# A change to a kernel

A Trainium2 kernel in raw Bass. Each change is traced through the code before it is run; then its result is given, and at the end why.

## The inputs

From the reference program:

~~~python
D_MODEL = 2048
BATCH = 1
SEQ = 256
DEPTH = 2
N_MIXERS = 3
EPS = 1e-6
SB_HEADS = 16
SB_HEAD_DIM = D_MODEL // SB_HEADS
SB_BLOCK = 128
GM_WIDTH = D_MODEL
GM_GROUPS = 16
GM_GROUP_DIM = GM_WIDTH // GM_GROUPS
GM_CHUNK = 128
RET_HEADS = 8
RET_QK_DIM = D_MODEL // RET_HEADS
RET_V_DIM = 2 * D_MODEL // RET_HEADS
RET_CHUNK = 128
ROPE_BASE = 10000.0
D_FF = -(-8 * D_MODEL // (3 * 256)) * 256
kernel_name = "hybrid_sb_gmlp_retention_trunk"
_drawn_inputs = setup_inputs
def setup_inputs(seed: int = 0) -> dict:
    key = jax.random.key(seed)
    ks = jax.random.split(key, 20)
    D, f32 = D_MODEL, jnp.float32
    n_sb = len(range(0, DEPTH, N_MIXERS))
    n_gm = len(range(1, DEPTH, N_MIXERS))
    n_ret = len(range(2, DEPTH, N_MIXERS))
    def w(k, shape, fan_in):
        return jax.random.normal(k, shape, f32) * (fan_in ** -0.5)
    def gain(k, shape):
        return 1.0 + 0.02 * jax.random.normal(k, shape, f32)
    return {
        "x": jax.random.normal(ks[0], (BATCH, SEQ, D), f32),
        "sb_norm": gain(ks[1], (n_sb, D)),
        "sb_w_qkv": w(ks[2], (n_sb, D, 3 * D), D),
        "sb_w_o": w(ks[3], (n_sb, D, D), D),
        "gm_norm": gain(ks[4], (n_gm, D)),
        "gm_w_in": w(ks[5], (n_gm, D, 2 * GM_WIDTH), D),
        "gm_v_norm": gain(ks[6], (n_gm, GM_WIDTH)),
        "gm_w_s": w(ks[7], (n_gm, GM_GROUPS, GM_CHUNK, GM_CHUNK), GM_CHUNK),
        "gm_b_s": 1.0 + 0.1 * jax.random.normal(ks[8], (n_gm, GM_GROUPS, GM_CHUNK), f32),
        "gm_w_o": w(ks[9], (n_gm, GM_WIDTH, D), GM_WIDTH),
        "ret_norm": gain(ks[10], (n_ret, D)),
        "ret_w_qkvg": w(ks[11], (n_ret, D, 6 * D), D),
        "ret_gn": gain(ks[12], (n_ret, 2 * D)),
        "ret_w_o": w(ks[13], (n_ret, 2 * D, D), 2 * D),
        "ffn_norm": gain(ks[14], (DEPTH, D)),
        "ffn_w_gate_up": w(ks[15], (DEPTH, D, 2 * D_FF), D),
        "ffn_w_down": w(ks[16], (DEPTH, D_FF, D), D_FF),
        "final_norm": gain(ks[17], (D,)),
    }
def setup_inputs(seed=0):
    import zlib
    import numpy as np
    out = dict(_drawn_inputs(seed))
    spreads = {}
    factors = {'sb_norm': 3.363,
     'gm_norm': 4.231,
     'gm_v_norm': 24.365,
     'ffn_norm': 3.083,
     'final_norm': 7.972,
     'gm_b_s': 2.741}
    for name, (base, spread) in spreads.items():
        noise = np.random.default_rng([zlib.crc32(name.encode()), seed]).standard_normal(out[name].shape)
        drawn = base * np.exp(spread * noise) if base else spread * noise
        out[name] = __import__('jax').numpy.asarray(drawn.astype(out[name].dtype))
    for name, factor in factors.items():
        out[name] = (out[name] * factor).astype(out[name].dtype)
    return out
~~~

## The kernel

This version passes the check below. Parts that the changes do not touch are left out, as marked.

~~~python
import concourse.bass as bass
from concourse import mybir
from contextlib import ExitStack
def hybrid_trunk(nc, x, sb_norm, sb_w_qkv, sb_w_o, gm_norm, gm_w_in, gm_v_norm, gm_w_s, gm_b_s, gm_w_o,
                 ffn_norm, ffn_w_gate_up, ffn_w_down, final_norm, out):
    f32 = mybir.dt.float32
    f32r = mybir.dt.float32r
    bf16 = mybir.dt.bfloat16
    ALU = mybir.AluOpType
    ACT = mybir.ActivationFunctionType
    AX = mybir.AxisListType
    P = 128
    Q = 32
    S, D = x.shape
    RT = S // P
    F = ffn_w_down.shape[1]
    CH = 512
    KD = D // P
    KF = F // P
    ND = D // CH
    NF = F // CH
    TC = CH // P
    HEADS, DH = 16, D // 16
    HG = TC
    EPS = 1e-6
    SB_SCALE = float(DH) ** -0.5
    RING = 4
    LEAD = 3
    KP = 2
    PD = KD // KP
    PF = KF // KP
    assert PD % RING == 0 and 2 * PF % RING == 0
    AT_QKV = 0
    AT_SBO = AT_QKV + 3 * ND * PD
    AT_UP = [AT_SBO + ND * PD, 0]
    AT_DOWN = [AT_UP[0] + 2 * NF * PD, 0]
    AT_GMI = AT_DOWN[0] + ND * PF
    AT_GMO = AT_GMI + 2 * ND * PD
    AT_UP[1] = AT_GMO + ND * PD
    AT_DOWN[1] = AT_UP[1] + 2 * NF * PD
    PIECES = AT_DOWN[1] + ND * PF
    SBO_PAIR = [(c, p) for ps in (range(PD - TC // KP), range(PD - TC // KP, PD)) for c in range(2) for p in ps]
    def half(v):
        return v % 2
    ctx = ExitStack()
    with ctx:
        def sb(name, shape, dt=f32):
            return ctx.enter_context(nc.sbuf_tensor(name, shape, dt))
        def sem(name):
            return ctx.enter_context(nc.semaphore(name))
        h = sb("h", [P, RT, D])
        xT = sb("xT", [P, KD, 2, S], f32r)
        xT_hi, xT_lo = xT[:, :, 0], xT[:, :, 1]
        raw = sb("raw", [P, RING, KP, CH])
        w_hi = sb("w_hi", [P, RING, KP, CH], f32r)
        w_lo = sb("w_lo", [P, RING, KP, CH], f32r)
# ... lines 57 to 64 left out
        cols = sb("cols", [P, 5 * KD])
# ... lines 66 to 77 left out
        HB = KF * S * 4
        def at(name, offset, shape, dt=f32):
            return nc.alloc_sbuf_tensor_at(name, shape, dt, offset=R0 + offset)
# ... lines 81 to 83 left out
        FREE = KD * S * 4
        CB = RT * CH * 4
# ... lines 86 to 93 left out
        ZW = 3 * P
        ZB = ZW * 4
# ... lines 96 to 103 left out
        ws_raw = at("ws_raw", FREE, [P, KD, P])
        u_s = at("u_s", FREE + KD * P * 4, [P, RT, CH])
        ws_cur = at("ws_cur", FREE + KD * P * 4 + CB, [P, TC, P])
        acc = ctx.enter_context(nc.psum_tensor("acc", [P, 2 * RT * CH], f32))
        tp = [ctx.enter_context(nc.psum_tensor(f"tp{i}", [P, TC * S], f32)) for i in range(2)]
        raw_loaded = [sem(f"raw_loaded{i}") for i in range(RING)]
        hi_ready, lo_ready, used = sem("hi_ready"), sem("lo_ready"), sem("used")
        consts_filled, consts_ready = sem("consts_filled"), sem("consts_ready")
        first_loaded, rows_loaded = sem("first_loaded"), sem("rows_loaded")
        rows_turned, cols_ready = sem("rows_turned"), sem("cols_ready")
        x_loaded = [sem(f"x_loaded{c}") for c in range(ND)]
        x0_rest_loaded, w0_half_loaded = sem("x0_rest_loaded"), sem("w0_half_loaded")
        w0_half_hi, w0_half_lo, warm_filled = sem("w0_half_hi"), sem("w0_half_lo"), sem("warm_filled")
        n_turned = [sem(f"n{m}_turned") for m in range(4)]
        n_hi = [sem(f"n{m}_hi") for m in range(4)]
        n_lo = [sem(f"n{m}_lo") for m in range(4)]
        n_sq = [sem(f"n{m}_sq") for m in range(5)]
        n_step, n_total, n_rstd = ({m: sem(f"n{m}_{what}") for m in (0, 1, 2, 3, 5)}
                                   for what in ("step", "total", "rstd"))
        q_out, k_out, v_high, v_out = sem("q_out"), sem("k_out"), sem("v_high"), sem("v_out")
        qk_turned, qkT_high, qkT_ready = sem("qk_turned"), sem("qkT_high"), sem("qkT_ready")
        z_ready, sig_ready = sem("z_ready"), sem("sig_ready")
        scan_ready, prod_ready, prob_ready = sem("scan_ready"), sem("prod_ready"), sem("prob_ready")
        pT_turned, pT_high, pT_ready = sem("pT_turned"), sem("pT_high"), sem("pT_ready")
        o_ready, o_hi, o_lo = sem("o_ready"), sem("o_hi"), sem("o_lo")
# ... lines 129 to 144 left out
        block = ctx.enter_context(nc.Block())
        def fills(base, it, per, p):
            return base // RING + it * (per // RING) + p // RING + 1
        def acc_at(chunk, rt):
            return acc[:, bass.ds(half(chunk) * (RT * CH) + rt * CH, CH)]
        def acc_both(chunk):
            return acc[:, bass.ds(half(chunk) * (RT * CH), RT * CH)].rearrange("p (r n) -> p r n", r=RT)
        def tile(t, k):
            return t[:, bass.ds(k, 1), :].rearrange("p k t -> p (k t)")
        @block.sync
        def _(sp):
            def load_x(cs, done):
                sp.dma_start(h[:, :, cs], x[:, cs].rearrange("(r p) n -> p r n", p=P)).then_inc(done, 16)
            def load(base, it, per, p, src, k0):
                if not (base == 0 and isinstance(it, int) and it == 0 and p < RING):
                    sp.wait_ge(lo_ready, base + it * per + p - RING + 1)
                sp.dma_start(raw[:, p % RING], src[:, k0:k0 + KP, :]).then_inc(raw_loaded[p % RING], 16)
            qkv = sb_w_qkv[0].rearrange("(k p) n -> p k n", p=P)
            def qkv_body(j, first):
                for sec in range(3):
                    src = qkv[:, :, bass.ds(j * CH + sec * D, CH)]
                    for p in range(PD):
                        if first and sec == 0 and p == 0:
                            load_x(slice(0, CH // 2), x_loaded[0])
                            sp.dma_start(raw[:, 0, 0:KP // 2], src[:, 0:KP // 2, :]).then_inc(w0_half_loaded, 16)
                            sp.dma_start(raw[:, 0, KP // 2:KP], src[:, KP // 2:KP, :]).then_inc(raw_loaded[0], 16)
                            load_x(slice(CH // 2, CH), x0_rest_loaded)
                            continue
                        if first and sec == 0 and 2 <= p < ND + 1:
                            load_x(slice((p - 1) * CH, p * CH), x_loaded[p - 1])
                        load(AT_QKV, j, 3 * PD, sec * PD + p, src, p * KP)
            def square(base, w, first=0):
                src = w.rearrange("(k p) n -> p k n", p=P)
                with sp.Fori(first, w.shape[1] // CH) as c:
                    for p in range(PD):
                        load(base, c, PD, p, src[:, :, bass.ds(c * CH, CH)], p * KP)
            def ffn(layer):
                up = ffn_w_gate_up[layer].rearrange("(k p) n -> p k n", p=P)
                with sp.Fori(0, NF) as i:
                    for sec in range(2):
                        src = up[:, :, bass.ds(i * CH + sec * F, CH)]
                        for p in range(PD):
                            load(AT_UP[layer], i, 2 * PD, sec * PD + p, src, p * KP)
                down = ffn_w_down[layer].rearrange("(k p) n -> p k n", p=P)
                with sp.Fori(0, ND // 2) as i:
                    for cc in range(2):
                        src = down[:, :, bass.ds(i * (2 * CH) + cc * CH, CH)]
                        for p in range(PF):
                            load(AT_DOWN[layer], i, 2 * PF, cc * PF + p, src, p * KP)
            qkv_body(0, True)
            with sp.Fori(1, ND) as j:
                qkv_body(j, False)
            w_o = sb_w_o[0].rearrange("(k p) n -> p k n", p=P)
            for s, (c, p) in enumerate(SBO_PAIR):
                load(AT_SBO, 0, 2 * PD, s, w_o[:, :, c * CH:(c + 1) * CH], p * KP)
            square(AT_SBO, sb_w_o[0], 2)
            ffn(0)
            w_in = gm_w_in[0].rearrange("(k p) n -> p k n", p=P)
            for sec in range(2):
                with sp.Fori(0, ND) as c:
                    for p in range(PD):
                        load(AT_GMI + sec * ND * PD, c, PD, p, w_in[:, :, bass.ds(c * CH + (1 - sec) * D, CH)], p * KP)
            square(AT_GMO, gm_w_o[0])
            ffn(1)
            o = out.rearrange("(r p) n -> p r n", p=P)
            for done, r, cs in ((out_r0, 0, slice(0, D)), (out_dve, 1, slice(0, D // 2)),
                                (out_act, 1, slice(D // 2, D))):
                sp.wait_ge(done, 1)
                sp.dma_start(o[:, r, cs], h[:, r, cs]).then_inc(stored, 16)
            sp.wait_ge(stored, 16 * 3)
        @block.gpsimd
        def _(pool):
            for t, v in ((ident[:, :], 0.0), (below[:, :], 1.0), (upto[:, :], 1.0), (stop[:, :], 1.0),
                         (minus_half[:, :], -0.5), (left[:, ZW:ZW + 2], 1.0)):
                nc.gpsimd.memset(t, v).then_inc(consts_filled, 1)
            pool.wait_ge(consts_filled, 6)
            def select(t, op, fill, base, pattern, mul):
                return nc.gpsimd.affine_select(out=t, in_=t, compare_op=op, fill=fill, base=base, pattern=pattern,
                                               channel_multiplier=mul)
            select(ident[:, :], ALU.not_equal, 1.0, 0, [[-1, P]], 1).then_inc(consts_ready, 1)
            select(below[:, :], ALU.is_gt, 0.0, 0, [[-1, P]], 1).then_inc(consts_ready, 1)
            select(upto[:, :], ALU.is_ge, 0.0, 0, [[1, P]], -1).then_inc(consts_ready, 1)
            select(stop[:, 0:P], ALU.is_ge, 0.0, 0, [[1, P]], -1).then_inc(consts_ready, 1)
            select(stop[:, P:3 * P], ALU.is_ge, 0.0, -P, [[1, 2 * P]], -1).then_inc(consts_ready, 1)
            for m, src in enumerate((ffn_norm[0], gm_norm[0], ffn_norm[1])):
                nc.gpsimd.dma_start(rows[m * KD:(m + 1) * KD, :],
                                    src.rearrange("(k p) -> k p", p=P)).then_inc(rows_loaded, 16)
            nc.gpsimd.dma_start(rows[3 * KD:4 * KD, :], gm_b_s[0]).then_inc(rows_loaded, 16)
            def power(m):
                pool.wait_ge(n_total[m], 1)
                nc.gpsimd.tensor_tensor(out=rstd[:, m, :], in0=total[:, m, :], in1=minus_half[:, :],
                                        op=ALU.pow).then_inc(n_rstd[m], 1)
            power(0)
            nc.gpsimd.dma_start(gain_bc[:, :], gm_v_norm[0:1, :].to_broadcast([P, D])).then_inc(vgain_loaded, 16)
            power(1)
            pool.wait_ge(used, AT_GMI)
            nc.gpsimd.dma_start(ws_raw[:, :, :], gm_w_s[0].rearrange("g t s -> t g s")).then_inc(ws_loaded, 16)
            power(2)
            power(5)
            pool.wait_ge(vn_ready, RT)
            nc.gpsimd.dma_start(gain_bc[:, :], final_norm[0:1, :].to_broadcast([P, D])).then_inc(fgain_loaded, 16)
            power(3)
            for r in range(RT):
                pool.wait_ge(total_r[r], 1)
                nc.gpsimd.tensor_tensor(out=rstd[:, 4, r:r + 1], in0=total[:, 4, r:r + 1],
                                        in1=minus_half[:, r:r + 1], op=ALU.pow).then_inc(rstd_r[r], 1)
        @block.scalar
        def _(act):
            act.dma_start(rows_first[:, :], sb_norm[0].rearrange("(k p) -> k p", p=P)).then_inc(first_loaded, 16)
            def split(base, it, per, p):
                act.wait_ge(raw_loaded[p % RING], 16 * fills(base, it, per, p))
                if not (base == 0 and isinstance(it, int) and it == 0 and p < RING):
                    act.wait_ge(used, base + it * per + p - RING + 1)
                nc.scalar.activation(w_hi[:, p % RING], raw[:, p % RING], ACT.Copy).then_inc(hi_ready, 1)
            def ahead(base, it, per, p):
                if not (base == AT_DOWN[1] and isinstance(it, int) and base + it * per + p + LEAD >= PIECES):
                    split(base, it, per, p + LEAD)
            def turned_gained(m, c, seen):
                act.wait_ge(n_turned[m], seen)
                for k in range(TC):
                    last = nc.scalar.activation(tile(xT_hi, c * TC + k),
                                                tp[0 if m or half(c) == 0 else 1][:, k * S:(k + 1) * S], ACT.Copy,
                                                scale=cols[:, bass.ds(c * TC + (m * KD + k), 1)])
                last.then_inc(n_hi[m], 1)
            def x_pair_gained(u, seen):
                act.wait_ge(n_turned[0], seen)
                for k in (2 * u, 2 * u + 1):
                    last = nc.scalar.activation(tile(xT_hi, k), tp[half(k // TC)][:, (k % TC) * S:(k % TC + 1) * S],
                                                ACT.Copy, scale=cols[:, k:k + 1])
                last.then_inc(n_hi[0], 1)
            def squares(m, c, src):
                for r in range(RT):
                    last = nc.scalar.activation(junk[:, r], src[:, r], ACT.Square,
                                                accum_out=sumsq[:, m, r, bass.ds(c, 1)])
                last.then_inc(n_sq[m], 1)
            def norm_chunk(m, c):
                turned_gained(m, c, c + 1)
                nc.scalar.activation(h[:, :, bass.ds(c * CH, CH)], res[:, :, :], ACT.Copy)
                squares(m, c, res)
            def q_or_k(j, sec, dst, done, t_end):
                act.wait_ge(used, AT_QKV + j * (3 * PD) + t_end)
                for r in range(RT):
                    last = nc.scalar.activation(dst[:, r], acc_at(j * 3 + sec, r), ACT.Copy, scale=rstd[:, 0, r:r + 1])
                last.then_inc(done, 1)
            def qkT_highs(g, second):
                act.wait_ge(qk_turned, g * 2 + (1 + second))
                dst = kT_hi if second else qT_hi
                nc.scalar.activation(dst[:, :, :], tp[second][:, :].rearrange("p (h t) -> p h t", h=HG),
                                     ACT.Copy).then_inc(qkT_high, 1)
            def v_highs(j):
                act.wait_ge(used, AT_QKV + j * (3 * PD) + 3 * PD)
                for r in range(RT):
                    last = nc.scalar.activation(v_hi[:, r], acc_at(j * 3 + 2, r), ACT.Copy, scale=rstd[:, 0, r:r + 1])
                last.then_inc(v_high, 1)
            def sigmoids(g, i):
                act.wait_ge(z_ready, g * HG + (i + 1))
                nc.scalar.activation(keep[:, :], tp[0][:, 0:ZW], ACT.Sigmoid, scale=-SB_SCALE)
                nc.scalar.activation(take[:, :], tp[0][:, 0:ZW], ACT.Sigmoid, scale=SB_SCALE).then_inc(sig_ready, 1)
            def probT_high(g, i):
                act.wait_ge(pT_turned, g * HG + (i + 1))
                nc.scalar.activation(probT_hi[:, :], tp[0][:, CH:CH + ZW], ACT.Copy).then_inc(pT_high, 1)
            def o_high(g, i):
                act.wait_ge(o_ready, g * HG + (i + 1))
                nc.scalar.activation(tile(hid_hi, g * HG + i), tp[1][:, (i % 2) * CH:(i % 2) * CH + S],
                                     ACT.Copy).then_inc(o_hi, 1)
            def attention(g, t):
                if t == 1:
                    qkT_highs(g, 0)
                if t == 3:
                    qkT_highs(g, 1)
                for i in range(HG):
                    if t == 9 + 4 * i:
                        o_high(g, i)
                    if t == 7 + 4 * i:
                        probT_high(g, i)
                for i in range(HG):
                    if t == 5 + 4 * i:
                        sigmoids(g, i)
            act.wait_ge(rows_turned, 1)
            nc.scalar.activation(cols[:, 0:KD], tp[1][:, 0:KD], ACT.Copy).then_inc(cols_ready, 1)
            act.wait_ge(cols_ready, 1)
            x_pair_gained(0, 1)
            act.wait_ge(w0_half_loaded, 16)
            nc.scalar.activation(w_hi[:, 0, 0:KP // 2], raw[:, 0, 0:KP // 2], ACT.Copy).then_inc(w0_half_hi, 1)
            act.wait_ge(raw_loaded[0], 16)
            nc.scalar.activation(w_hi[:, 0, KP // 2:KP], raw[:, 0, KP // 2:KP], ACT.Copy).then_inc(hi_ready, 1)
            x_pair_gained(1, 2)
            split(AT_QKV, 0, 3 * PD, 1)
            split(AT_QKV, 0, 3 * PD, 2)
            def qkv_round(j, with_attention):
                for t in range(3 * PD):
                    if not with_attention and t < 3:
                        x_pair_gained(2 * t + 2, 3 + t)
                        x_pair_gained(2 * t + 3, 3 + t)
                    ahead(AT_QKV, j, 3 * PD, t)
                    if not with_attention:
                        if 3 <= t < 3 + ND:
                            c = t - 3
                            if c:
                                act.wait_ge(n_sq[0], c)
                            squares(0, c, h[:, :, c * CH:(c + 1) * CH])
                        if t == 6:
                            act.wait_ge(rows_turned, 2)
                            nc.scalar.activation(cols[:, KD:5 * KD], tp[0][:, 0:4 * KD],
                                                 ACT.Copy).then_inc(cols_ready, 1)
                    if t == PD - 1:
                        if not with_attention:
                            act.wait_ge(n_rstd[0], 1)
                        q_or_k(j, 0, q_s, q_out, PD)
                    if t == 2 * PD - 1:
                        q_or_k(j, 1, k_s, k_out, 2 * PD)
                    if t == 3 * PD - 1:
                        v_highs(j)
                    if with_attention:
                        attention(j - 1, t)
# ... lines 360 to 363 left out
            for s in range(2 * PD):
# ... lines 365 to 376 left out
                if s == 2 * PD - 1:
                    norm_chunk(1, 0)
            def residual_rest(m, base, first):
                with act.Fori(first, ND) as c:
                    for p in range(PD):
                        ahead(base, c, PD, p)
                        if p == 1:
                            norm_chunk(m, c - 1)
            residual_rest(1, AT_SBO, 2)
            def gate_silu(layer, i):
                act.wait_ge(used, AT_UP[layer] + PD + i * (2 * PD))
                for r in range(RT):
                    last = nc.scalar.activation(gate[:, r], acc_at(0, r), ACT.Silu,
                                                scale=rstd[:, 1 + 2 * layer, r:r + 1])
                last.then_inc(gate_ready[layer], 1)
            def hidden_high(layer, i):
                act.wait_ge(f_turned[layer], i + 1)
                nc.scalar.activation(hid_hi[:, bass.ds(i * TC, TC), :],
                                     tp[1][:, :].rearrange("p (k t) -> p k t", k=TC), ACT.Copy).then_inc(f_hi[layer], 1)
            def ffn_up(layer):
                m = 1 + 2 * layer
# ... lines 398 to 422 left out
            def gelu(c, dst):
                act.wait_ge(used, AT_GMI + PD + c * PD)
                for r in range(RT):
                    last = nc.scalar.activation(dst[r], acc_at(c, r), ACT.Gelu_apprx_tanh, scale=rstd[:, 2, r:r + 1])
                last.then_inc(gelu_ready, 1)
            def ws_evac(n):
                act.wait_ge(ws_turned, n + 1)
                nc.scalar.activation(wsT[:, n * 8:(n + 1) * 8, :], tp[1][:, :].rearrange("p (g t) -> p g t", g=8),
                                     ACT.Copy).then_inc(wsT_ready, 1)
            for p in range(PD):
                ahead(AT_GMI, 0, PD, p)
# ... lines 434 to 446 left out
            def y_high(c):
                act.wait_ge(y_turned, c + 1)
                nc.scalar.activation(hid_hi[:, bass.ds(c * TC, TC), :],
                                     tp[0][:, :].rearrange("p (k t) -> p k t", k=TC), ACT.Copy).then_inc(y_hi, 1)
            def u_chunk(c, carried):
                for p in range(PD):
                    ahead(AT_GMI + ND * PD, c, PD, p)
                    if p == 1 and carried:
                        y_high(c - 1)
                    if p == PD - 1:
                        gelu(c + ND, [u_s[:, r] for r in range(RT)])
# ... lines 458 to 466 left out
            def final_squares(c):
                act.wait_ge(res_ready[3], c + 1)
                squares(4, c, h[:, :, c * CH:(c + 1) * CH])
            def last_squares():
                for r in range(RT):
                    act.wait_ge(res_ready[3], ND + r)
                    nc.scalar.activation(junk[:, r], h[:, r, (ND - 1) * CH:ND * CH], ACT.Square,
                                         accum_out=sumsq[:, 4, r, ND - 1:ND]).then_inc(n_sq[4], 1)
# ... lines 475 to 487 left out
            act.wait_ge(gained, ND + 1)
            nc.scalar.activation(h[:, 1, D // 2:], h[:, 1, D // 2:], ACT.Copy, scale=rstd[:, 4, 1:2]).then_inc(out_act, 1)
        @block.vector
        def _(dve):
            def split(base, it, per, p):
                dve.wait_ge(hi_ready, base + it * per + p + 1)
                nc.vector.tensor_tensor(w_lo[:, p % RING], raw[:, p % RING], w_hi[:, p % RING].bitcast(f32),
                                        ALU.subtract).then_inc(lo_ready, 1)
            def ahead(base, it, per, p):
                if not (base == AT_DOWN[1] and isinstance(it, int) and base + it * per + p + LEAD >= PIECES):
                    split(base, it, per, p + LEAD)
            def gained_low(m, c, seen):
                dve.wait_ge(n_hi[m], seen)
                for k in range(TC):
                    last = nc.vector.scalar_tensor_tensor(
                        out=tile(xT_lo, c * TC + k), in0=tp[0 if m or half(c) == 0 else 1][:, k * S:(k + 1) * S],
                        scalar=cols[:, bass.ds(c * TC + (m * KD + k), 1)], in1=tile(xT_hi, c * TC + k).bitcast(f32),
                        op0=ALU.mult, op1=ALU.subtract)
                last.then_inc(n_lo[m], 1)
            def x_pair_low(u):
                dve.wait_ge(n_hi[0], u + 1)
                for k in (2 * u, 2 * u + 1):
                    last = nc.vector.scalar_tensor_tensor(
                        out=tile(xT_lo, k), in0=tp[half(k // TC)][:, (k % TC) * S:(k % TC + 1) * S],
                        scalar=cols[:, k:k + 1], in1=tile(xT_hi, k).bitcast(f32), op0=ALU.mult, op1=ALU.subtract)
                last.then_inc(n_lo[0], 1)
            def mean_square(m, seen):
                dve.wait_ge(n_sq[m], seen)
                nc.vector.tensor_reduce(out=total[:, m, :], in_=sumsq[:, m], op=ALU.add, axis=AX.X).then_inc(n_step[m], 1)
                dve.wait_ge(n_step[m], 1)
                nc.vector.tensor_scalar(total[:, m, :], total[:, m, :], 1.0 / D, EPS, ALU.mult,
                                        ALU.add).then_inc(n_total[m], 1)
            def add_residual(which, chunk, seen, dst):
                dve.wait_ge(used, seen)
                nc.vector.tensor_tensor(dst, acc_both(chunk), h[:, :, bass.ds(chunk * CH, CH)],
                                        ALU.add).then_inc(res_ready[which], 1)
            def v_lows(j):
                dve.wait_ge(v_high, j + 1)
                for r in range(RT):
                    last = nc.vector.scalar_tensor_tensor(out=v_lo[:, r], in0=acc_at(j * 3 + 2, r),
                                                          scalar=rstd[:, 0, r:r + 1], in1=v_hi[:, r].bitcast(f32),
                                                          op0=ALU.mult, op1=ALU.subtract)
                last.then_inc(v_out, 1)
            def qkT_lows(g, second):
                dve.wait_ge(qkT_high, g * 2 + (1 + second))
                dst, high = (kT_lo, kT_hi) if second else (qT_lo, qT_hi)
                nc.vector.tensor_tensor(dst[:, :, :], tp[second][:, :].rearrange("p (h t) -> p h t", h=HG),
                                        high[:, :, :].bitcast(f32), ALU.subtract).then_inc(qkT_ready, 1)
            def probT_lows(g, i):
                dve.wait_ge(pT_high, g * HG + (i + 1))
                nc.vector.tensor_tensor(probT_lo[:, :], tp[0][:, CH:CH + ZW], probT_hi[:, :].bitcast(f32),
                                        ALU.subtract).then_inc(pT_ready, 1)
            def break_stick(g, i):
                n = g * HG + (i + 1)
                dve.wait_ge(sig_ready, n)
                nc.vector.tensor_tensor_scan(left[:, ZW - 1::-1], keep[:, ZW - 1::-1], stop[:, ZW - 1::-1], 1.0,
                                             ALU.mult, ALU.max).then_inc(scan_ready, 1)
                dve.wait_ge(scan_ready, n)
                nc.vector.tensor_tensor(prob[:, :], take[:, :], left[:, 1:ZW + 1], ALU.mult).then_inc(prod_ready, 1)
                dve.wait_ge(prod_ready, n)
                for b in (0, 2):
                    last = nc.vector.tensor_tensor(prob[:, b * P:(b + 1) * P], prob[:, b * P:(b + 1) * P], below[:, :],
                                                   ALU.mult)
                last.then_inc(prob_ready, 1)
            def o_low(g, i):
                dve.wait_ge(o_hi, g * HG + (i + 1))
                nc.vector.tensor_tensor(tile(hid_lo, g * HG + i), tp[1][:, (i % 2) * CH:(i % 2) * CH + S],
                                        tile(hid_hi, g * HG + i).bitcast(f32), ALU.subtract).then_inc(o_lo, 1)
            def attention(g, t):
                if t == 1:
                    qkT_lows(g, 0)
                if t == 3:
                    qkT_lows(g, 1)
                for i in range(HG):
                    if t == 9 + 4 * i:
                        o_low(g, i)
                    if t == 7 + 4 * i:
                        probT_lows(g, i)
                for i in range(HG):
                    if t == 5 + 4 * i:
                        break_stick(g, i)
            nc.vector.memset(junk[:, :, :], 0.0).then_inc(warm_filled, 1)
            dve.wait_ge(cols_ready, 1)
            x_pair_low(0)
            dve.wait_ge(w0_half_hi, 1)
            nc.vector.tensor_tensor(w_lo[:, 0, 0:KP // 2], raw[:, 0, 0:KP // 2], w_hi[:, 0, 0:KP // 2].bitcast(f32),
                                    ALU.subtract).then_inc(w0_half_lo, 1)
            dve.wait_ge(hi_ready, 1)
            nc.vector.tensor_tensor(w_lo[:, 0, KP // 2:KP], raw[:, 0, KP // 2:KP],
                                    w_hi[:, 0, KP // 2:KP].bitcast(f32), ALU.subtract).then_inc(lo_ready, 1)
            x_pair_low(1)
            split(AT_QKV, 0, 3 * PD, 1)
            split(AT_QKV, 0, 3 * PD, 2)
            dve.wait_ge(consts_ready, 5)
            def qkv_round(j, with_attention):
                for t in range(3 * PD):
                    if t < 3 and not with_attention:
                        x_pair_low(2 * t + 2)
                        x_pair_low(2 * t + 3)
                    ahead(AT_QKV, j, 3 * PD, t)
                    if t == 6 and not with_attention:
                        mean_square(0, ND)
                    if with_attention:
                        attention(j - 1, t)
                    if t == 3 * PD - 1:
                        if not with_attention:
                            dve.wait_ge(n_rstd[0], 1)
                        v_lows(j)
            qkv_round(0, False)
            with dve.Fori(1, ND) as j:
                qkv_round(j, True)
            g = ND - 1
            for s in range(2 * PD):
# ... lines 601 to 614 left out
                if s == 2 * PD - 1:
                    gained_low(1, 0, 1)
                    dve.wait_ge(n_sq[1], 1)
                    add_residual(0, 1, AT_SBO + 2 * PD, res[:, :, :])
            def residual_rest(which, m, base, first):
                with dve.Fori(first, ND) as c:
                    for p in range(PD):
                        ahead(base, c, PD, p)
                        if p == 1:
                            gained_low(m, c - 1, c)
                        if p == PD - 1:
                            dve.wait_ge(n_sq[m], c)
                            add_residual(which, c, base + PD + c * PD, res[:, :, :])
            residual_rest(0, 1, AT_SBO, 2)
            def up_out(layer, i):
                dve.wait_ge(used, AT_UP[layer] + 2 * PD + i * (2 * PD))
                dve.wait_ge(gate_ready[layer], i + 1)
                for r in range(RT):
                    last = nc.vector.scalar_tensor_tensor(
                        out=res[:, r], in0=acc_at(1, r), scalar=rstd[:, 1 + 2 * layer, r:r + 1], in1=gate[:, r],
                        op0=ALU.mult, op1=ALU.mult)
                last.then_inc(f_res[layer], 1)
# ... lines 637 to 646 left out
            def hidden_low(layer, i):
                dve.wait_ge(f_hi[layer], i + 1)
                ks = bass.ds(i * TC, TC)
                nc.vector.tensor_tensor(hid_lo[:, ks, :], tp[1][:, :].rearrange("p (k t) -> p k t", k=TC),
                                        hid_hi[:, ks, :].bitcast(f32), ALU.subtract).then_inc(f_lo[layer], 1)
            def ffn_up(layer):
                m = 1 + 2 * layer
# ... lines 654 to 686 left out
            def v_stats(c):
                dve.wait_ge(gelu_ready, c + 1)
                for r in range(RT):
                    last = nc.vector.bn_stats(tile(stats[:, r], c), vn[:, r, bass.ds(c * CH, CH)])
                last.then_inc(stats_ready, 1)
# ... lines 692 to 704 left out
            def norm_v(r):
                dve.wait_ge(n_rstd[5], 1)
                nc.vector.tensor_scalar(vn[:, r], vn[:, r], moments[:, r, 0:1], rstd[:, 5, r:r + 1], ALU.subtract,
                                        ALU.mult).then_inc(vn_step, 1)
                dve.wait_ge(vn_step, r + 1)
                nc.vector.tensor_tensor(vn[:, r], vn[:, r], gain_bc[:, :], ALU.mult).then_inc(vn_ready, 1)
            def ws_mask(c):
                for g in range(TC):
                    last = nc.vector.tensor_tensor(ws_cur[:, g], tile(wsT, c * TC + g), upto[:, :], ALU.mult)
                last.then_inc(ws_cur_ready, 1)
# ... lines 715 to 725 left out
            def y_low(c):
                dve.wait_ge(y_hi, c + 1)
                ks = bass.ds(c * TC, TC)
                nc.vector.tensor_tensor(hid_lo[:, ks, :], tp[0][:, :].rearrange("p (k t) -> p k t", k=TC),
                                        hid_hi[:, ks, :].bitcast(f32), ALU.subtract).then_inc(y_lo, 1)
            dve.wait_ge(stats_ready, ND)
            for r in range(RT):
# ... lines 733 to 765 left out
            def gain_final(c):
                dve.wait_ge(n_sq[4], c + 1)
                for r in range(RT):
                    last = nc.vector.tensor_tensor(h[:, r, c * CH:(c + 1) * CH], h[:, r, c * CH:(c + 1) * CH],
                                                   gain_bc[:, c * CH:(c + 1) * CH], ALU.mult)
                last.then_inc(gained, 1)
# ... lines 772 to 784 left out
            def last_add(r):
                nc.vector.tensor_tensor(h[:, r, last_cs], acc_at(ND - 1, r), h[:, r, last_cs],
                                        ALU.add).then_inc(res_ready[3], 1)
            def last_mean_square(r):
                dve.wait_ge(n_sq[4], ND + r)
                nc.vector.tensor_reduce(out=total[:, 4, r:r + 1], in_=sumsq[:, 4, r], op=ALU.add,
                                        axis=AX.X).then_inc(step_r[r], 1)
                dve.wait_ge(step_r[r], 1)
                nc.vector.tensor_scalar(total[:, 4, r:r + 1], total[:, 4, r:r + 1], 1.0 / D, EPS, ALU.mult,
                                        ALU.add).then_inc(total_r[r], 1)
                nc.vector.tensor_tensor(h[:, r, last_cs], h[:, r, last_cs], gain_bc[:, last_cs],
                                        ALU.mult).then_inc(gained, 1)
            dve.wait_ge(first_rows, ND // 2)
            last_add(0)
            last_mean_square(0)
            dve.wait_ge(used, PIECES)
            last_add(1)
            dve.wait_ge(rstd_r[0], 1)
            dve.wait_ge(gained, ND)
            nc.vector.tensor_scalar(h[:, 0], h[:, 0], rstd[:, 4, 0:1], None, ALU.mult).then_inc(out_r0, 1)
            last_mean_square(1)
            dve.wait_ge(rstd_r[1], 1)
            nc.vector.tensor_scalar(h[:, 1, 0:D // 2], h[:, 1, 0:D // 2], rstd[:, 4, 1:2], None,
                                    ALU.mult).then_inc(out_dve, 1)
        @block.tensor
        def _(pe):
            def piece(base, it, per, p, chunk, k0, K, hi, lo, halves=False):
                if halves:
                    pe.wait_ge(w0_half_lo, 1)
                else:
                    pe.wait_ge(lo_ready, base + it * per + p + 1)
                for k in range(KP):
                    if halves and k == KP // 2:
                        pe.wait_ge(lo_ready, base + it * per + p + 1)
                    kt = k0 + k
                    for r in range(RT):
                        rs = slice(r * P, (r + 1) * P)
                        dst = acc_at(chunk, r)
                        nc.tensor.matmul(dst, hi[:, kt, rs], w_hi[:, p % RING, k], start=(kt == 0), stop=False)
                        nc.tensor.matmul(dst, hi[:, kt, rs], w_lo[:, p % RING, k], start=False, stop=False)
                        last = nc.tensor.matmul(dst, lo[:, kt, rs], w_hi[:, p % RING, k], start=False,
                                                stop=(kt == K - 1))
                last.then_inc(used, 1)
            def turn(dst, src):
                for k in range(TC):
                    for r in range(RT):
                        last = nc.tensor.transpose(dst[:, k * S + r * P:k * S + (r + 1) * P],
                                                   src[:, r, k * P:(k + 1) * P], ident[:, :])
                return last
            def turn_rows(dst, src, n):
                nc.tensor.transpose(dst, src[:, :], ident[0:n, 0:n]).then_inc(rows_turned, 1)
            def turn_x(c):
                pe.wait_ge(x_loaded[c], 16)
                if c == 1:
                    pe.wait_ge(cols_ready, 1)
                if c >= 2:
                    pe.wait_ge(n_lo[0], 2 * (c - 1))
                turn(tp[c % 2], h[:, :, c * CH:(c + 1) * CH]).then_inc(n_turned[0], 1)
            def turn_x0(u, loaded):
                pe.wait_ge(loaded, 16)
                for k in (2 * u, 2 * u + 1):
                    for r in range(RT):
                        last = nc.tensor.transpose(tp[0][:, k * S + r * P:k * S + (r + 1) * P],
                                                   h[:, r, k * P:(k + 1) * P], ident[:, :])
                last.then_inc(n_turned[0], 1)
            def warm_up(n):
                pe.wait_ge(warm_filled, 1)
                for _ in range(n):
                    nc.tensor.matmul(acc[:, 0:CH], junk[:, 0, 0:P], junk[:, 0, :], start=True, stop=True)
            def turn_qk(g, second):
                if not second:
                    pe.wait_ge(q_out, g + 1)
                    pe.wait_ge(k_out, g + 1)
                    pe.wait_ge(v_out, g + 1)
                turn(tp[second], k_s if second else q_s).then_inc(qk_turned, 1)
# ... lines 860 to 872 left out
            def turn_prob(g, i):
                pe.wait_ge(prob_ready, g * HG + (i + 1))
                if i:
                    pe.wait_ge(pT_ready, g * HG + i)
                for b in range(3):
                    last = nc.tensor.transpose(tp[0][:, CH + b * P:CH + (b + 1) * P], prob[:, b * P:(b + 1) * P],
                                               ident[:, :])
                last.then_inc(pT_turned, 1)
# ... lines 881 to 898 left out
                        values(g, i)
                    if t == 7 + 4 * i:
                        turn_prob(g, i)
                for i in range(HG):
                    if t == 5 + 4 * i:
                        scores(g, i)
            def qkv_round(j, with_attention):
                for sec in range(3):
                    for p in range(PD):
                        t = sec * PD + p
                        if p == 0 and (with_attention or sec == 2):
                            pe.wait_ge((k_out, v_out, q_out)[sec], j + (1 if sec == 2 else 0))
                        if not with_attention and sec == 0:
                            pe.wait_ge(n_lo[0], p + 1)
                        piece(AT_QKV, j, 3 * PD, t, j * 3 + sec, p * KP, KD, xT_hi, xT_lo,
                              halves=not with_attention and t == 0)
                        if not with_attention and t < 3:
                            turn_x(1 + t)
                        if not with_attention and t == 5:
                            pe.wait_ge(rows_loaded, 4 * 16)
                            turn_rows(tp[0][:, 0:4 * KD], rows, 4 * KD)
                        if with_attention:
                            attention(j - 1, t)
            warm_up(7)
            pe.wait_ge(consts_ready, 1)
            pe.wait_ge(first_loaded, 16)
            turn_rows(tp[1][:, 0:KD], rows_first, KD)
            turn_x0(0, x_loaded[0])
            turn_x0(1, x0_rest_loaded)
            qkv_round(0, False)
            with pe.Fori(1, ND) as j:
                qkv_round(j, True)
            g = ND - 1
            pe.wait_ge(k_out, ND)
            for s, (c, p) in enumerate(SBO_PAIR):
                if p * KP >= (ND - 1) * TC and c == 0:
                    pe.wait_ge(o_lo, p * KP + KP)
                elif s == 0:
                    pe.wait_ge(o_lo, (ND - 1) * HG)
                if p == 0 and c == 1:
                    pe.wait_ge(v_out, ND)
                piece(AT_SBO, 0, 2 * PD, s, c, p * KP, KD, hid_hi, hid_lo)
                if s == 0:
                    turn_qk(g, 0)
# ... lines 943 to 952 left out
            turn(tp[0], res).then_inc(n_turned[1], 1)
            def residual_rest(which, m, base, hi, lo, first):
                with pe.Fori(first, ND) as c:
                    for p in range(PD):
                        piece(base, c, PD, p, c, p * KP, KD, hi, lo)
                        if p == 1:
                            pe.wait_ge(res_ready[which], c)
                            turn(tp[0], res).then_inc(n_turned[m], 1)
            residual_rest(0, 1, AT_SBO, hid_hi, hid_lo, 2)
            def ffn_up(layer, which):
                m = 1 + 2 * layer
                for t in range(2 * PD):
                    p = t % PD
                    if t == 0:
                        pe.wait_ge(n_lo[m], ND - 1)
                    if t == (ND - 1) * TC // KP:
                        pe.wait_ge(n_lo[m], ND)
                    piece(AT_UP[layer], 0, 2 * PD, t, t // PD, p * KP, KD, xT_hi, xT_lo)
                    if t == 1:
# ... lines 972 to 994 left out
            for p in range(PD):
                if p == 0:
                    pe.wait_ge(n_lo[2], ND - 1)
                if p * KP == (ND - 1) * TC:
                    pe.wait_ge(n_lo[2], ND)
                piece(AT_GMI, 0, PD, p, 0, p * KP, KD, xT_hi, xT_lo)
                if p == 1:
# ... lines 1002 to 1049 left out
            for it in range(ND // 2):
# ... lines 1051 to 1061 left out
                for r in range(RT):
                    rs = slice(r * P, (r + 1) * P)
                    dst = acc_at(1, r)
                    for t in (2 * PF - 2, 2 * PF - 1):
                        if r == 0:
                            pe.wait_ge(lo_ready, AT_DOWN[1] + it * (2 * PF) + t + 1)
                        for k in range(KP):
                            kt = (t - PF) * KP + k
# ... lines 1070 to 1077 left out
_INS = ["x", "sb_norm", "sb_w_qkv", "sb_w_o", "gm_norm", "gm_w_in", "gm_v_norm", "gm_w_s", "gm_b_s", "gm_w_o",
        "ffn_norm", "ffn_w_gate_up", "ffn_w_down", "final_norm"]
def kernel(**inputs):
# ... lines 1081 to 1086 left out
    for name in _INS:
# ... lines 1088 to 1093 left out
        args.append(nc.dram_tensor(f"in_{name}", a.shape, _mybir.dt.from_np(a.dtype), kind="ExternalInput").ap())
    rows, width = arrays["in_x"].shape
    out = nc.dram_tensor("out_0", (rows, width), _mybir.dt.float32, kind="ExternalOutput").ap()
# ... lines 1097 to 1100 left out
~~~

## The check

Each version is built for the chip and then run in the instruction-level simulator with its race detector on. The run must end, and the outputs must be finite and agree with the reference within bounds. A version can fail by a data race, a semaphore race, a deadlock, NaN or inf, wrong values, a read of memory that it has not written, or a refusal by the build. The simulator fills memory that was never written with NaN and refuses most reads of bytes that still belong to an earlier tile.

## Change 1, to the kernel above

~~~diff
--- before.py
+++ after.py
@@ -113,7 +113,7 @@
         rows_turned, cols_ready = sem("rows_turned"), sem("cols_ready")
         x_loaded = [sem(f"x_loaded{c}") for c in range(ND)]
         x0_rest_loaded, w0_half_loaded = sem("x0_rest_loaded"), sem("w0_half_loaded")
-        w0_half_hi, w0_half_lo, warm_filled = sem("w0_half_hi"), sem("w0_half_lo"), sem("warm_filled")
+        half_hi, half_lo, warm_filled = sem("half_hi"), sem("half_lo"), sem("warm_filled")
         n_turned = [sem(f"n{m}_turned") for m in range(4)]
         n_hi = [sem(f"n{m}_hi") for m in range(4)]
         n_lo = [sem(f"n{m}_lo") for m in range(4)]
@@ -165,8 +165,8 @@
                     src = qkv[:, :, bass.ds(j * CH + sec * D, CH)]
                     for p in range(PD):
                         if first and sec == 0 and p == 0:
+                            sp.dma_start(raw[:, 0, 0:KP // 2], src[:, 0:KP // 2, :]).then_inc(w0_half_loaded, 16)
                             load_x(slice(0, CH // 2), x_loaded[0])
-                            sp.dma_start(raw[:, 0, 0:KP // 2], src[:, 0:KP // 2, :]).then_inc(w0_half_loaded, 16)
                             sp.dma_start(raw[:, 0, KP // 2:KP], src[:, KP // 2:KP, :]).then_inc(raw_loaded[0], 16)
                             load_x(slice(CH // 2, CH), x0_rest_loaded)
                             continue
@@ -266,12 +266,14 @@
                                                 tp[0 if m or half(c) == 0 else 1][:, k * S:(k + 1) * S], ACT.Copy,
                                                 scale=cols[:, bass.ds(c * TC + (m * KD + k), 1)])
                 last.then_inc(n_hi[m], 1)
-            def x_pair_gained(u, seen):
+            def x_tiles_gained(ks, seen):
                 act.wait_ge(n_turned[0], seen)
-                for k in (2 * u, 2 * u + 1):
-                    last = nc.scalar.activation(tile(xT_hi, k), tp[half(k // TC)][:, (k % TC) * S:(k % TC + 1) * S],
-                                                ACT.Copy, scale=cols[:, k:k + 1])
-                last.then_inc(n_hi[0], 1)
+                for k in ks:
+                    nc.scalar.activation(tile(xT_hi, k), tp[half(k // TC)][:, (k % TC) * S:(k % TC + 1) * S], ACT.Copy,
+                                         scale=cols[:, k:k + 1]).then_inc(n_hi[0], 1)
+            def split_half(p, n, done):
+                ks = slice(n * KP // 2, (n + 1) * KP // 2)
+                nc.scalar.activation(w_hi[:, p, ks], raw[:, p, ks], ACT.Copy).then_inc(done, 1)
             def squares(m, c, src):
                 for r in range(RT):
                     last = nc.scalar.activation(junk[:, r], src[:, r], ACT.Square,
@@ -320,22 +322,25 @@
                 for i in range(HG):
                     if t == 5 + 4 * i:
                         sigmoids(g, i)
+            act.wait_ge(w0_half_loaded, 16)
+            split_half(0, 0, half_hi)
             act.wait_ge(rows_turned, 1)
             nc.scalar.activation(cols[:, 0:KD], tp[1][:, 0:KD], ACT.Copy).then_inc(cols_ready, 1)
             act.wait_ge(cols_ready, 1)
-            x_pair_gained(0, 1)
-            act.wait_ge(w0_half_loaded, 16)
-            nc.scalar.activation(w_hi[:, 0, 0:KP // 2], raw[:, 0, 0:KP // 2], ACT.Copy).then_inc(w0_half_hi, 1)
+            x_tiles_gained((0, 1), 1)
             act.wait_ge(raw_loaded[0], 16)
-            nc.scalar.activation(w_hi[:, 0, KP // 2:KP], raw[:, 0, KP // 2:KP], ACT.Copy).then_inc(hi_ready, 1)
-            x_pair_gained(1, 2)
-            split(AT_QKV, 0, 3 * PD, 1)
+            split_half(0, 1, hi_ready)
+            x_tiles_gained((2, 3), 2)
+            act.wait_ge(raw_loaded[1], 16)
+            split_half(1, 0, half_hi)
+            split_half(1, 1, hi_ready)
+            x_tiles_gained((4, 5), 3)
             split(AT_QKV, 0, 3 * PD, 2)
+            x_tiles_gained((6, 7), 3)
             def qkv_round(j, with_attention):
                 for t in range(3 * PD):
-                    if not with_attention and t < 3:
-                        x_pair_gained(2 * t + 2, 3 + t)
-                        x_pair_gained(2 * t + 3, 3 + t)
+                    if not with_attention and t in (1, 2):
+                        x_tiles_gained(range((t + 1) * TC, (t + 2) * TC), 3 + t)
                     ahead(AT_QKV, j, 3 * PD, t)
                     if not with_attention:
                         if 3 <= t < 3 + ND:
@@ -504,13 +509,18 @@
                         scalar=cols[:, bass.ds(c * TC + (m * KD + k), 1)], in1=tile(xT_hi, c * TC + k).bitcast(f32),
                         op0=ALU.mult, op1=ALU.subtract)
                 last.then_inc(n_lo[m], 1)
-            def x_pair_low(u):
-                dve.wait_ge(n_hi[0], u + 1)
-                for k in (2 * u, 2 * u + 1):
-                    last = nc.vector.scalar_tensor_tensor(
+            def x_tiles_low(ks):
+                for k in ks:
+                    dve.wait_ge(n_hi[0], k // 2 * 2 + 2)
+                    nc.vector.scalar_tensor_tensor(
                         out=tile(xT_lo, k), in0=tp[half(k // TC)][:, (k % TC) * S:(k % TC + 1) * S],
-                        scalar=cols[:, k:k + 1], in1=tile(xT_hi, k).bitcast(f32), op0=ALU.mult, op1=ALU.subtract)
-                last.then_inc(n_lo[0], 1)
+                        scalar=cols[:, k:k + 1], in1=tile(xT_hi, k).bitcast(f32), op0=ALU.mult,
+                        op1=ALU.subtract).then_inc(n_lo[0], 1)
+            def split_half(p, n, ready, seen, done):
+                ks = slice(n * KP // 2, (n + 1) * KP // 2)
+                dve.wait_ge(ready, seen)
+                nc.vector.tensor_tensor(w_lo[:, p, ks], raw[:, p, ks], w_hi[:, p, ks].bitcast(f32),
+                                        ALU.subtract).then_inc(done, 1)
             def mean_square(m, seen):
                 dve.wait_ge(n_sq[m], seen)
                 nc.vector.tensor_reduce(out=total[:, m, :], in_=sumsq[:, m], op=ALU.add, axis=AX.X).then_inc(n_step[m], 1)
@@ -567,23 +577,21 @@
                     if t == 5 + 4 * i:
                         break_stick(g, i)
             nc.vector.memset(junk[:, :, :], 0.0).then_inc(warm_filled, 1)
+            split_half(0, 0, half_hi, 1, half_lo)
             dve.wait_ge(cols_ready, 1)
-            x_pair_low(0)
-            dve.wait_ge(w0_half_hi, 1)
-            nc.vector.tensor_tensor(w_lo[:, 0, 0:KP // 2], raw[:, 0, 0:KP // 2], w_hi[:, 0, 0:KP // 2].bitcast(f32),
-                                    ALU.subtract).then_inc(w0_half_lo, 1)
-            dve.wait_ge(hi_ready, 1)
-            nc.vector.tensor_tensor(w_lo[:, 0, KP // 2:KP], raw[:, 0, KP // 2:KP],
-                                    w_hi[:, 0, KP // 2:KP].bitcast(f32), ALU.subtract).then_inc(lo_ready, 1)
-            x_pair_low(1)
-            split(AT_QKV, 0, 3 * PD, 1)
+            x_tiles_low((0, 1))
+            split_half(0, 1, hi_ready, 1, lo_ready)
+            x_tiles_low((2, 3))
+            split_half(1, 0, half_hi, 2, half_lo)
+            split_half(1, 1, hi_ready, 2, lo_ready)
+            x_tiles_low((4, 5))
             split(AT_QKV, 0, 3 * PD, 2)
+            x_tiles_low((6, 7))
             dve.wait_ge(consts_ready, 5)
             def qkv_round(j, with_attention):
                 for t in range(3 * PD):
-                    if t < 3 and not with_attention:
-                        x_pair_low(2 * t + 2)
-                        x_pair_low(2 * t + 3)
+                    if t in (1, 2) and not with_attention:
+                        x_tiles_low(range((t + 1) * TC, (t + 2) * TC))
                     ahead(AT_QKV, j, 3 * PD, t)
                     if t == 6 and not with_attention:
                         mean_square(0, ND)
@@ -808,15 +816,19 @@
                                     ALU.mult).then_inc(out_dve, 1)
         @block.tensor
         def _(pe):
-            def piece(base, it, per, p, chunk, k0, K, hi, lo, halves=False):
-                if halves:
-                    pe.wait_ge(w0_half_lo, 1)
+            def piece(base, it, per, p, chunk, k0, K, hi, lo, first=False):
+                if first and p < 2:
+                    pe.wait_ge(half_lo, p + 1)
                 else:
                     pe.wait_ge(lo_ready, base + it * per + p + 1)
                 for k in range(KP):
-                    if halves and k == KP // 2:
-                        pe.wait_ge(lo_ready, base + it * per + p + 1)
                     kt = k0 + k
+                    if first:
+                        if p == 0 and k == KP // 2:
+                            turn_x0(1, x0_rest_loaded)
+                        if p < 2 and k == KP // 2:
+                            pe.wait_ge(lo_ready, p + 1)
+                        pe.wait_ge(n_lo[0], kt + 1)
                     for r in range(RT):
                         rs = slice(r * P, (r + 1) * P)
                         dst = acc_at(chunk, r)
@@ -838,7 +850,7 @@
                 if c == 1:
                     pe.wait_ge(cols_ready, 1)
                 if c >= 2:
-                    pe.wait_ge(n_lo[0], 2 * (c - 1))
+                    pe.wait_ge(n_lo[0], TC * (c - 1))
                 turn(tp[c % 2], h[:, :, c * CH:(c + 1) * CH]).then_inc(n_turned[0], 1)
             def turn_x0(u, loaded):
                 pe.wait_ge(loaded, 16)
@@ -908,10 +920,8 @@
                         t = sec * PD + p
                         if p == 0 and (with_attention or sec == 2):
                             pe.wait_ge((k_out, v_out, q_out)[sec], j + (1 if sec == 2 else 0))
-                        if not with_attention and sec == 0:
-                            pe.wait_ge(n_lo[0], p + 1)
                         piece(AT_QKV, j, 3 * PD, t, j * 3 + sec, p * KP, KD, xT_hi, xT_lo,
-                              halves=not with_attention and t == 0)
+                              first=not with_attention and sec == 0)
                         if not with_attention and t < 3:
                             turn_x(1 + t)
                         if not with_attention and t == 5:
@@ -924,7 +934,7 @@
             pe.wait_ge(first_loaded, 16)
             turn_rows(tp[1][:, 0:KD], rows_first, KD)
             turn_x0(0, x_loaded[0])
-            turn_x0(1, x0_rest_loaded)
+            warm_up(4)
             qkv_round(0, False)
             with pe.Fori(1, ND) as j:
                 qkv_round(j, True)
~~~

### Trace

1. The hunks, in order.
- Semaphores `w0_half_hi`, `w0_half_lo` become `half_hi`, `half_lo`.
- SP: the load of `raw[:, 0, 0:1]` moves ahead of `load_x(..., x_loaded[0])`.
- ACT: `x_tiles_gained` increments `n_hi[0]` once per tile; `split_half` is new.
- ACT prologue: reordered; piece 1 is split in halves; tiles 4..7 move before the round; tiles 8..15 come at t = 1, 2.
- DVE: `x_tiles_low` waits `n_hi[0] >= k // 2 * 2 + 2` and increments `n_lo[0]` per tile; `split_half` is new.
- DVE prologue: mirrors ACT.
- PE `piece`: `first` replaces `halves`; waits on `half_lo`, `lo_ready`, `n_lo[0]`; `turn_x0(1, ...)` moves inside piece 0.
- `turn_x`: threshold `TC * (c - 1)`.
- `qkv_round`: the `n_lo[0]` wait leaves; `first` covers all of sec 0.
- PE prologue: `warm_up(4)` replaces `turn_x0(1, ...)`; it writes `acc[:, 0:CH]`.

2. Sizes. S = 256, KD = 16, TC = 4, KP = 2, PD = 8. A bank holds 512 fp32 columns. `acc` has 2048 columns, four banks. Each `tp[i]` has 1024 columns, two banks. Tile k sits at columns `(k % 4) * 256` of `tp[(k // 4) % 2]`, so tiles 2u and 2u+1 share one bank: (0,1) and (2,3) in `tp[0]`, (4,5) and (6,7) in `tp[1]`, then (8,9) in `tp[0]` again.

3. SP order. Each of the four loads keeps its own semaphore and its destinations are disjoint. ACT waits `w0_half_loaded >= 16` before `split_half(0, 0, ...)` and `raw_loaded[0] >= 16` before `split_half(0, 1, ...)`; both halves of `raw[:, 0]` are covered.

4. Does the increment per tile let ACT and DVE meet in one bank? The Trainium skill, page "PSUM — Partial Sum Buffer", states that two engines on one bank and quadrant collide even when both read, and that the ScalarE and VectorE queues are strict FIFO. DVE thresholds: k = 0, 1 need 2; k = 2, 3 need 4; k = 8, 9 need 10; k = 14, 15 need 16. ACT issues tiles 0..15 in ascending order, so value 2u+2 means both ACT reads of that bank are finished. ACT's next reads are in the other bank: while DVE reads (8,9), ACT reads (10,11). The line `dve.wait_ge(n_hi[0], k // 2 * 2 + 2)` closes this, and it also orders the `xT_hi` write before its read.

5. PE writes to `tp` against readers. `n_turned[0]` counts: `turn_x0(0)` 1, `turn_x0(1)` 2, `turn_x(1)` 3, `turn_x(2)` 4, `turn_x(3)` 5. ACT waits 1 for (0,1), 2 for (2,3), 3 for (4..7), `3 + t` = 4 for (8..11), 5 for (12..15): each matches its producer.
- `turn_x0(1)` writes the second bank of `tp[0]`, its first use, while readers are in the first bank.
- `turn_x(1)` overwrites `tp[1]` after `cols_ready >= 1`, the increment on ACT's read of `tp[1][:, 0:KD]`.
- `turn_x(2)` overwrites `tp[0]` after `n_lo[0] >= 4`: DVE has read tiles 0..3, and tile 3 waited on `n_hi[0] >= 4`.
- `turn_x(3)` overwrites `tp[1]` after `n_lo[0] >= 8`: tiles 4..7 are read by both engines.
- `turn_rows(tp[0][:, 0:64])` at t = 5 follows piece 5, whose k = 1 waits `n_lo[0] >= 12`, so tiles 8..11 are out.

6. The removed wait `pe.wait_ge(n_lo[0], p + 1)`. Its replacement is `n_lo[0] >= kt + 1` per k, from 1 at kt = 0 to 16 at kt = 15. Since `first` holds for p = 0..7 of sec 0, every tile of `xT_hi` and `xT_lo` is waited for before its first matmul. The printed uses of `n_hi[0]` and `n_lo[0]` are all converted; `turned_gained` and `gained_low` appear with m = 1 or through `residual_rest` and `norm_chunk`, and their other calls lie in left-out lines.

7. Weight halves. `half_hi` gets 1 from (0,0) and 2 from (1,0); `hi_ready` gets 1 from (0,1), 2 from (1,1), 3 from `split(..., 2)`. DVE waits `half_hi` 1, `hi_ready` 1, `half_hi` 2, `hi_ready` 2, then 3. `lo_ready` counts 1, 2, 3 in the same way, so the ring numbering is unchanged. PE piece p < 2 waits `half_lo >= p + 1` for k = 0 and `lo_ready >= p + 1` for k = 1; piece 2 onward takes the `else`. Is `raw[:, 1]` overwritten early? The load of piece 5 waits `lo_ready >= 2`, raised by DVE's second-half subtract, which follows the first half in its queue and waited `hi_ready >= 2`, raised after both ACT reads. The wait `raw_loaded[1] >= 16` equals `16 * fills(0, 0, 24, 1)` = 16, and the dropped `split` had no `used` wait for p < RING.

8. Can the waits form a cycle? PE: `turn_x0(0)`; piece 0, k = 0 needs `half_lo` 1 and `n_lo` 1, which need only `cols_ready` and `n_turned` 1. At k = 1 `turn_x0(1)` issues first, then `lo_ready` 1 and `n_lo` 2, which precede tiles (2,3) on both queues. `turn_x(1)` gives 3. Piece 1 needs `half_lo` 2, `lo_ready` 2, `n_lo` 4; all come before `x_tiles_gained((4, 5), 3)`. `turn_x(2)` gives 4. Piece 2 needs `lo_ready` 3, `n_lo` 6; `turn_x(3)` needs 8, all from the prologues. ACT round: t = 0 splits piece 3 with no `used` wait; t = 1 does tiles 8..11, then piece 4 needs `used` 1; t = 2 does tiles 12..15 after `n_turned` 5, then piece 5 needs `used` 2. SP loads x chunks 1..3 before pieces 2..4, ahead of its first `lo_ready` wait. Every wait has a producer earlier in this order.

9. Accumulation. `warm_up(4)` writes acc bank 0 with `start=True, stop=True`, after `turn_x0(0)` and before piece 0; no other engine reads that bank until `used >= 8`. It reads `junk`, written by the memset behind `warm_filled`. ACT first rewrites `junk` in `squares` at t = 3, after its t = 1 wait on `used >= 1`, an increment on a later matmul; the page "TensorE: Matmul & The Clock Gate" states that matmuls start and end in program order. Piece 0 at kt = 0 has `start=True` and overwrites the warm-up result. The transposes of `turn_x0(1)` now fall inside the open groups of acc banks 0 and 1; by the PSUM page a first matmul clears bits only in its own bank, here a bank of `tp[0]`, so the partial sums survive.

10. Operands and names. `w_hi[:, p, ks]` and `w_lo[:, p, ks]` have shape [128, 1, 512] in SBUF from partition 0. The scale `cols[:, k:k + 1]` is read after `cols_ready >= 1` on both engines. `turn_x0` is defined before `piece` is called. Parts of attention, scores, values, ffn_up, u_chunk and kernel are left out and are not judged.

11. Weighing. No printed line yields a race, a cycle or a wrong count. The riskiest new access is DVE reading `tp` while ACT now signals per tile, closed by `dve.wait_ge(n_hi[0], k // 2 * 2 + 2)`; next is `turn_x(2)` overwriting `tp[0]`, closed by `TC * (c - 1)`. The version should pass.

Verdict before the run: it passes the check (chance of passing: 85 in 100).

### Result

The version passed the check. It also gave the right result on a Trainium2 chip.

## Why change 1 passed

A near version failed with a data race:

~~~text
PsumBankConflict: PSUM bank conflict (core 0): DVE READ(tp0) and the earlier Activation READ(tp0) both use PSUM bank 4, partitions 0-31, and nothing orders them: the earlier instruction is Activation instruction #5 and engine DVE is only synchronized with Activation instructions through #4.
Prior Instruction I-1705 : ACT Activation out=[dt.float32r@xT_set+512:[[8192, 128], [1, 256]]] in=[dt.float32@tp0_set+256:[[1024, 128], [1, 256]], 0, dt.float32@cols_set+1:[[80, 128], [1, 1]], 0] func=ActivationFunctionType.Copy  update:S[n0_hi]++1
[cut]
~~~

From that version to this one:

~~~diff
--- before.py
+++ after.py
@@ -512,5 +512,5 @@
             def x_tiles_low(ks):
                 for k in ks:
-                    dve.wait_ge(n_hi[0], k + 1)
+                    dve.wait_ge(n_hi[0], k // 2 * 2 + 2)
                     nc.vector.scalar_tensor_tensor(
                         out=tile(xT_lo, k), in0=tp[half(k // TC)][:, (k % TC) * S:(k % TC + 1) * S],
~~~

The weak point is the new increment of `n_hi[0]` after every tile. A tile spans S = 256 fp32 columns and a bank holds 512, so tiles 2u and 2u+1 share one bank of `tp`, and both ACT and DVE read it. The deciding rule comes from the Trainium skill, page "PSUM — Partial Sum Buffer": two engines on one bank and quadrant at once collide, reads against reads included, even on disjoint columns. The message applies the same rule.

`dve.wait_ge(n_hi[0], k // 2 * 2 + 2)` keeps it right. The thresholds 2, 2, 4, 4, up to 16, 16 hold DVE until ACT has read both tiles of the bank.

The near version waits `k + 1`. For k = 0 that is 1, raised by tile 0 alone. I-1705 is ACT's read of tile 1: input `tp0_set+256`, scale `cols_set+1`, output `xT_set+512`. Bank 4 is the first bank of `tp[0]`, after the four banks of `acc`. The DVE read is not printed; it is likely tile 0, columns 0..255.

In the kernel before the change, `x_pair_gained` put `last.then_inc(n_hi[0], 1)` on the second tile of each pair, which gave the same protection. The near version on a chip: not run.

The trace in hindsight. The forecast was right. Steps 2 and 4 decided it: step 2 placed tile pairs in one bank, and step 4 tied the thresholds 2, 4, 10 and 16 to the line the near version lacks.

Step 8 has one false phrase: `half_lo` 1 and `n_lo` 1 "need only `cols_ready` and `n_turned` 1". `half_lo` 1 needs `half_hi` 1, which ACT raises after `w0_half_loaded >= 16`. That load is SP's first and has no wait, so no cycle follows.

Step 6 rested on left-out lines for other calls of `turned_gained` and `gained_low`, and step 10 left those parts unjudged; the passing check shows no fault from them. The right result on the chip agrees with step 9 on transposes inside the open accumulation groups.

To carry over. When a semaphore between two engines that read the same PSUM tensor moves from one increment per group to one per tile, compute which tiles share a 2 KiB bank, and check that the second reader's threshold covers all of the first reader's accesses to that bank.
